# A change to a kernel

A Trainium2 kernel in raw Bass. Each change is traced through the code before it is run; then its result is given, and at the end why.

## The inputs

From the reference program:

~~~python
D_MODEL = 1024
BATCH = 1
SEQ = 256
DEPTH = 2
CHUNK = 64
Q_BLOCK = 128
MLA_HEADS = 8
MLA_NOPE = 64
MLA_ROPE = 32
MLA_V = 64
Q_LORA = 384
KV_LORA = 256
ROPE_THETA = 10000.0
SB_HEADS = 8
SB_DIM = 64
C_HEADS = 16
C_DIM = 64
LEFT_CHUNKS = 8
BAND = (LEFT_CHUNKS + 1) * CHUNK
REL_CLIP = 256
D_FF = -(-8 * D_MODEL // (3 * 256)) * 256
EVEN_IN = Q_LORA + KV_LORA + MLA_ROPE + 3 * SB_HEADS * SB_DIM
MIX_EVEN = MLA_HEADS * MLA_V + SB_HEADS * SB_DIM
MIX_ODD = C_HEADS * C_DIM
N_EVEN = (DEPTH + 1) // 2
N_ODD = DEPTH // 2
RMS_EPS = 1e-6
DEPTH_2 = 1
HEAD_DIM = 64
W_BR = D_MODEL // 2
N_BRANCH = 3
H_A = W_BR // HEAD_DIM
MOBA_BLOCK = 256
MOBA_TOPK = 3
MOBA_QCHUNK = 32
DIL_PAIRS = ((128, 1), (512, 4), (2048, 16))
N_DIL = len(DIL_PAIRS)
H_B = W_BR // HEAD_DIM
DIL_QCHUNK = 64
H_C = W_BR // HEAD_DIM
KV_C = 2
SWA_WINDOW = 128
N_BUCKETS = 32
REL_MAX_DIST = 2048
H_TOT = H_A + N_DIL * H_B + H_C
OFF_A = 0
OFF_B = H_A
OFF_C = H_A + N_DIL * H_B
EPS = 1e-6
def setup_inputs(seed=0):
    out = dict(first_inputs(seed))
    for name, value in second_inputs(seed + 1).items():
        if name != "x":
            out[name + "_2"] = value
    return out
def setup_inputs(seed=0):
    import zlib
    import numpy as np
    out = dict(_drawn_inputs(seed))
    spreads = {}
    factors = {'ev_g_cq': 8.0,
     'ev_g_ckv': 6.355,
     'od_rel_bias': 4.66,
     'ln_g_2': 8.0,
     'qk_g_2': 8.0,
     'sinks_2': 189.834,
     'rel_bias_2': 2.863}
    for name, (base, spread) in spreads.items():
        noise = np.random.default_rng([zlib.crc32(name.encode()), seed]).standard_normal(out[name].shape)
        drawn = base * np.exp(spread * noise) if base else spread * noise
        out[name] = __import__('jax').numpy.asarray(drawn.astype(out[name].dtype))
    for name, factor in factors.items():
        out[name] = (out[name] * factor).astype(out[name].dtype)
    return out
~~~

## The kernel

This version passes the check below. Parts that the changes do not touch are left out, as marked.

~~~python
import math
from contextlib import ExitStack
import numpy as np
import concourse.bass as bass
from concourse import mybir
P = 128
TB = 2
S = TB * P
D = 1024
KT = D // P
FF = 2816
FT = 256
# ... lines 13 to 37 left out
        self.bank = 0
# ... lines 39 to 43 left out
def build_program(nc, x, w_in0, w_uq, w_ukv, w_out0, w_qkv, rel_band, w_out1, w_gate, w_up, w_down, g_final,
# ... lines 45 to 52 left out
    with ctx:
# ... lines 54 to 186 left out
        unit_used = sem("unit_used")
# ... lines 188 to 202 left out
        qkT_done = sem("qkT_done")
        qkT_read = sem("qkT_read")
# ... lines 205 to 351 left out
        def _(pool):
# ... lines 353 to 375 left out
            def windows(rows, first, width, count):
                return bass.AP(rows.tensor, first, [[1, P], [width, count], [1, S]])
            pool.wait_ge(h_ready, 4)
            for g in range(2):
                pool.wait_ge(unit_used, FFN_UNITS[0] + 2 + 8 * g)
# ... lines 381 to 387 left out
            for g in range(2):
                pool.wait_ge(unit_used, FFN_UNITS[1] + 2 + 7 * g)
                pool.dma_start(bias[:, g, :, :], windows(rel_rows, 8 * g * REL, REL, 8)).then_inc(bias_full[g], 16)
            for g in range(2, 4):
                pool.wait_ge(unit_used, FFN_UNITS[1] + 2 + 7 * g)
# ... lines 393 to 423 left out
        def _(pe):
# ... lines 425 to 431 left out
            def half_unit(o, x_hi, x_lo, kts, parts, blk, first, last, inside=None):
# ... lines 433 to 436 left out
                for k, kt in enumerate(kts):
# ... lines 438 to 442 left out
                    mm(o, xh, wh[:, k, :], start=first and k == 0, stop=False)
# ... lines 444 to 448 left out
            def chunk_unit(x_hi, x_lo, kts, width, first, last, between=None, banks=acc[0:2], reads=0, inside=None):
                pe.wait_ge(lo_done, n.unit + 1)
                parts = unit_parts(len(kts), width)
                for blk in range(TB):
                    if between:
                        between(blk)
                    if first and reads is not None:
                        since(pe, acc_read, (n.chunk - reads) * 2 + (blk - 1))
                    done = half_unit(banks[blk][:, 0:width], x_hi, x_lo, kts, parts, blk, first, last,
# ... lines 458 to 460 left out
                done.then_inc(unit_used, 1)
# ... lines 462 to 464 left out
            def first_unit():
# ... lines 466 to 469 left out
                done.then_inc(unit_used, 1)
                n.next_unit()
            def second_unit():
                part_high_first(4, 0, 2, (first_hi, 4), (first_lo, 4))
                done = part_high_first(4, 2, 2, (hi_done, 2), (lo_done, 2))
                done.then_inc(unit_used, 1)
# ... lines 476 to 504 left out
            def proj_half(kts, blk, first, last, ahead=0):
# ... lines 506 to 509 left out
                for k, kt in enumerate(kts):
                    xh, xl = oT_hi[:, kt, tokens(blk)], oT_lo[:, kt, tokens(blk)]
                    for i, (xp, wp) in enumerate(((xh, wh), (xh, wl), (xl, wh))):
                        for half in range(2):
                            done = mm(acc[2 * blk + half][:, :], xp, wp[:, k, 512 * half:512 * half + 512],
                                      start=first and k == 0 and i == 0, stop=last and k == 1 and i == 2)
                if blk == 0 and last:
                    done.then_inc(proj_done, 1)
                if blk == 1:
                    done.then_inc(unit_used, 1)
                    n.next_unit()
            def proj_unit(kts, first, last):
                for blk in range(TB):
                    proj_half(kts, blk, first, last)
# ... lines 524 to 555 left out
            def closing_unit(kt0, ahead=0, norm=None, low=None):
# ... lines 557 to 561 left out
                def columns(bank, blk, cols, first=False):
                    for k, kt in enumerate((kt0, kt0 + 1)):
                        xh, xl = oT_hi[:, kt, tokens(blk)], oT_lo[:, kt, tokens(blk)]
                        for j, (xp, wp) in enumerate(((xh, wh), (xh, wl), (xl, wh))):
                            if low is not None and (blk, k, j) == (0, 0, 2):
                                pe.wait_ge(turned_lo, low)
                            done = mm(bank, xp, wp[:, k, cols], start=first and k == 0 and j == 0, stop=k == 1 and j == 2)
# ... lines 569 to 579 left out
                if norm is None:
                    columns(acc[3][:, 0:256], 1, last_parts[0]).then_inc(proj_done, 1)
                    columns(turn_banks[0][:, 0:256], 1, last_parts[1], first=True).then_inc(unit_used, 1)
                    return
                piece(1, 1).then_inc(unit_used, 1)
# ... lines 585 to 618 left out
                        mm(logit_tile("mla", i // 2)[:, i % 2, cols], qkT[rows, 2, q0:q0 + P], kT_mla[rows, 2, 0:P * blk + P],
                           start=blk == 0, stop=False, skip_group_check=True)
# ... lines 621 to 627 left out
                                done = mm(logit_tile("mla", t)[HD * half:HD * half + HD, j, cols], qkT[rows, t // 2, q0:q0 + HD],
                                          kT_mla[rows, t // 2, k0:k0 + P * blk + P], start=False, stop=True,
                                          skip_group_check=True)
# ... lines 631 to 693 left out
                        v = v_mla[:, blk, c0:c0 + HD] if kind == "mla" else value_columns(t, blk, c0, v_tile)
# ... lines 695 to 874 left out
            def halves(x_hi, x_lo, kts, width, first, last, between, banks=acc[0:2], reads=0, inside=None):
# ... lines 876 to 878 left out
                chunk_unit(x_hi, x_lo, kts, width, first, last, run, banks, reads, inside)
# ... lines 880 to 882 left out
            def output_piece(kt0, i, blk, halves=(0, 1), first=False, last=False, low=None):
# ... lines 884 to 887 left out
                for k, kt in enumerate((kt0, kt0 + 1)):
                    xh, xl = oT_hi[:, kt, tokens(blk)], oT_lo[:, kt, tokens(blk)]
                    for j, (xp, wp) in enumerate(((xh, wh), (xh, wl), (xl, wh))):
                        if low is not None and (k, j) == (0, 2):
                            pe.wait_ge(out_read, low)
                        for half in halves:
                            done = mm(acc[2 * blk + half][:, :], xp, wp[:, k, 512 * half:512 * half + 512],
                                      start=first and k == 0 and j == 0, stop=last and k == 1 and j == 2)
                return done
            def band_mixer():
# ... lines 898 to 927 left out
                output_piece(0, 0, 1, first=True)
                probs(6)()
                pe.wait_ge(acc_read, copied + 12)
                output_piece(0, 0, 0, first=True).then_inc(unit_used, 1)
                probs(7)()
                output_piece(2, 1, 0)
                pe.wait_ge(prT_act, pair0 + 6)
                pe.wait_ge(prT_dve, pair0 + 6)
                for t in range(4, 8):
                    vals(t)()
                output_piece(2, 1, 1).then_inc(unit_used, 1)
                pe.wait_ge(out_read, pair0 + 6)
                output_piece(4, 2, 0)
                output_piece(4, 2, 1).then_inc(unit_used, 1)
                n.pair = pair0 + 8
                pe.wait_ge(out_read, n.pair)
                closing_unit(6, 3, FFN1)
            def first_mixer():
                def stick_turns(t0, copied):
                    def run():
                        pe.wait_ge(acc_read, copied)
                        if t0:
                            pe.wait_ge(turned_lo, n.bank)
                        for j in range(2):
                            turn_tokens(t0 + j, (side_banks if t0 else turn_banks)[j])
                    return run
                def sb_logits(t):
                    return lambda: logits("sb", t, 0, 0)
                def sb_probs(t):
                    return lambda: turn_probs("sb", t, 0)
                def sb_values(t):
                    def run():
                        pe.wait_ge(acc_read, 10)
                        values("sb", t, 0)
                    return run
                def all_turned():
                    pe.wait_ge(prT_act, 4)
                    pe.wait_ge(prT_dve, 4)
                def turn_cq():
                    pe.wait_ge(acc_read, 4)
                    turn(lambda k, blk: cq[:, blk, P * k:P * k + P], 3, side_banks)
                def turn_ckv():
                    pe.wait_ge(acc_read, 8)
                    pe.wait_ge(qkT_read, 3)
                    turn(lambda k, blk: ckv[:, blk, P * k:P * k + P], 2, side_banks)
                def turn_queries():
                    pe.wait_ge(qk_ready, 1)
                    pe.wait_ge(logit_read, 4)
                    for i in range(2):
                        turn_two(q_nope, 2 * i, mla_banks[i])
                def turn_keys():
                    pe.wait_ge(qkT_read, 4 + 1)
                    pe.wait_ge(acc_read, 16)
                    turn_two(k_nope, 0, mla_banks[3])
                    pe.wait_ge(qkT_read, 4 + 2)
                    turn_rope(k_rope, 1, mla_banks[4])
                order = (4, 6, 0, 2)
                def out_piece(i, blk, halves=(0, 1), first=False, last=False, low=None):
                    return output_piece(order[i], i, blk, halves, first, last, low)
                none = ()
                first_unit()
                second_unit()
                n.chunk = n.chunk + 1
                halves(uT_hi, uT_lo, range(4), 384, True, False, (none, none), acc[2:4], None, stick_turns(0, 2))
                halves(uT_hi, uT_lo, range(4, 8), 384, False, True, ((sb_logits(0), sb_logits(1)), none), acc[2:4], None)
                chunk_of(512, none, none, (turn_cq,), (sb_probs(0),), reads=1)
                chunk_of(288, (sb_probs(1),), (stick_turns(2, 6),), none, (sb_logits(2), sb_logits(3)))
                chunk_of(512, none, none, (turn_ckv,), none)
                pe.wait_ge(turned_lo, n.bank - 1)
                halves(oT_hi, oT_lo, range(3), 384, True, True, (none, none))
                halves(oT_hi, oT_lo, range(3), 384, True, True, ((sb_probs(2),), none))
                pe.wait_ge(turned_lo, n.bank)
                halves(uT_hi, uT_lo, range(2), 512, True, True, ((sb_probs(3),), none))
                halves(uT_hi, uT_lo, range(2), 512, True, True,
                       ((all_turned, sb_values(0), sb_values(1), sb_values(2), sb_values(3)), (turn_queries,)))
                turn_rope(q_rope, 2, mla_banks[2])
                turn_keys()
                pe.wait_ge(lo_done, n.unit + 1)
                pe.wait_ge(out_read, 2)
                pe.wait_ge(qkT_read, 4 + 3)
                out_piece(0, 1, first=True)
                pe.wait_ge(acc_read, 18)
                turn_two(k_nope, 2, mla_banks[5])
# ... lines 1011 to 1021 stand in the diff
                out_piece(1, 1, (0,))
                turn_probs("mla", 1, 4)
                out_piece(1, 1, (1,)).then_inc(unit_used, 1)
                values("mla", 0, 4)
                values("mla", 1, 4)
                turn_probs("mla", 2, 4)
                pe.wait_ge(out_hi, 6)
                out_piece(2, 0, low=6)
                values("mla", 2, 4)
                turn_probs("mla", 3, 4)
                out_piece(2, 1, (0,))
                values("mla", 3, 4)
                out_piece(2, 1, (1,)).then_inc(unit_used, 1)
                n.pair = 8
                pe.wait_ge(out_read, 8)
                closing_unit(2, 3, FFN0)
            def swiglu(norm):
                n0, b0 = n.written, n.bank
                def step_unit(c, k0):
                    pe.wait_ge(lo_done, n.unit + 1)
                    step_ps = turn_ps if isinstance(c, int) and c == 0 else pair_ps
                    if k0 == 0 and not (isinstance(c, int) and c < 2):
                        pe.wait_ge(u_ready, n0 + c)
                    parts = unit_parts(4, 2 * FT)
                    for blk in range(TB):
                        done = half_unit(step_ps[:, blk, :], uT_hi, uT_lo, range(k0, k0 + 4), parts, blk,
                                         k0 == 0, k0 == 4)
                    done.then_inc(unit_used, 1)
                    n.next_unit()
                def turn_hidden(c):
                    pe.wait_ge(u_ready, n0 + c + 1)
                    since(pe, turned_lo, b0 + c)
                    turn(lambda k, blk: hid[:, blk, P * k:P * k + P], 2, turn_banks)
                def down(c, first, last):
                    pe.wait_ge(turned_lo, b0 + c + 1)
                    proj_unit((0, 1), first, last)
                def step(c, first):
                    step_unit(c, 0)
                    turn_hidden(c - 1)
                    step_unit(c, 4)
                    down(c - 1, first, False)
                def last_step(c):
                    step_unit(c, 0)
                    turn_hidden(c - 1)
                    step_unit(c, 4)
                    pe.wait_ge(turned_lo, b0 + c)
                    proj_half((0, 1), 0, False, False)
                    wh, wl = [w[:, n.slot, :].rearrange("p (k c) -> p k c", k=2) for w in (w_hi, w_lo)]
                    for k in range(2):
                        if k == 1:
                            turn_hidden(c)
                        xh, xl = oT_hi[:, k, tokens(1)], oT_lo[:, k, tokens(1)]
                        for xp, wp in ((xh, wh), (xh, wl), (xl, wh)):
                            for half in range(2):
                                done = mm(acc[2 + half][:, :], xp, wp[:, k, 512 * half:512 * half + 512],
                                          start=False, stop=False)
                    done.then_inc(unit_used, 1)
                    n.next_unit()
                step_unit(0, 0)
                step_unit(0, 4)
                step(1, True)
                u0 = n.unit
                with pe.Fori(2, NF - 1) as c:
                    n.unit = u0 + (c - 2) * 3
                    step(c, False)
                n.unit = u0 + 3 * (NF - 3)
                last_step(NF - 1)
                pe.wait_ge(turned_hi, b0 + NF)
                n.written, n.bank = n0 + NF, b0 + NF
                closing_unit(2, norm=norm, low=b0 + NF)
            turn_input()
            first_mixer()
            swiglu(MIX1)
            band_mixer()
            swiglu(LN2)
            first_group()
            project_and_attend("last", 36, 5, v_tiles[0], None, 3)
            project_and_attend("last", 42, 7, v_tiles[1], v_tiles[0], classes=True)
            project_and_attend_classes((512, 512, 512), 48, v_tiles[0], v_tiles[1], 9, classes=True)
            project_and_attend_classes((512, 512, 256), 54, v_tiles[1])
# ... lines 1102 to 1139 left out
        def _(act):
# ... lines 1141 to 1153 left out
            def round_unit(ahead=2, width=UNIT):
                slot = (n.slot + ahead) % RING
                act.wait_ge(raw_full[slot], raw_target(n, ahead))
                since(act, unit_used, n.unit + ahead - (RING - 1))
# ... lines 1158 to 1215 left out
            def copy_block(blk, copies):
                if blk == 0:
                    act.wait_ge(blk0_done, n.chunk + 1)
                else:
                    act.wait_ge(unit_used, n.unit)
# ... lines 1221 to 1365 left out
            def gates_and_attend(chunks, kind, head0, gains, after_gates, branch_turned):
# ... lines 1367 to 1372 left out
                def first():
                    exponentiate(kind, 0, pair0, head0)
                later = chunks[0](first)
# ... lines 1376 to 1634 left out
            def swiglu():
                n0, b0 = n.written, n.bank
                def gate(c):
                    act.wait_ge(unit_used, n.unit)
# ... lines 1639 to 1785 left out
        def _(dve):
# ... lines 1787 to 1842 left out
            def add_quarter(i, unit=0):
# ... lines 1844 to 1846 left out
                else:
                    dve.wait_ge(unit_used, n.unit + unit)
# ... lines 1849 to 1925 left out
            def normalise(kind, t, pair0):
                dve.wait_ge(prob_done, pair0 + (t + 1))
                link(v.reciprocal(rtotal[:, t % 2, :, :], total8[:, :, 2 * (t % 4):2 * (t % 4) + 2]))
                for blk in range(TB):
                    for j in range(2):
                        pr = probs_of(kind, t)[:, j, key_cols(blk)[0]]
                        done = v.tensor_scalar_mul(pr, pr, rtotal[:, t % 2, blk, j:j + 1])
                done.then_inc(normed, 1)
# ... lines 1934 to 1958 left out
            def band_mixer():
# ... lines 1960 to 1964 left out
                def norm(t):
                    normalise("band", t, pair0)
# ... lines 1967 to 2080 left out
            def gates_and_attend(kind, head0, bias_of, full, gate, first, weights, turned_split):
# ... lines 2082 to 2095 left out
                first()
# ... lines 2097 to 2105 left out
                n.pair = pair0 + 4
            def head_sums():
                n.squares = n.squares + 1
                dve.wait_ge(squared, n.squares)
                n.sums = n.sums + 1
                v.tensor_reduce(stat[:, 0, :], square[:, :, :].rearrange("p b (n d) -> p (b n) d", d=HD),
                                op=ALU.add, axis=AX.X).then_inc(summed, 1)
            def head_norm(i):
                def run():
                    dve.wait_ge(summed, n.sums)
                    sharpen(stat[:, 0, :], stat[:, 1, :], stat[:, 2, :], stat[:, 3, :], HD)
                    q = qkv[:, i, :, :].rearrange("p b (n d) -> p (b n) d", d=HD)
                    v.tensor_tensor(q, q, stat[:, 2, :].unsqueeze(2).broadcast_to([P, 16, HD]), ALU.mult)\
                        .then_inc(qk_ready, 1)
                    n.qk = n.qk + 1
                    dve.wait_ge(qk_ready, n.qk)
                return run
            n.sums, n.qk = 0, 0
            def rotate(x, t, rows, out):
                c, s = [cs[:, :, i, :].unsqueeze(2).broadcast_to([P, TB, rows, 32]) for i in range(2)]
                v.tensor_tensor(t[:, :, :, 0:16], x[:, :, :, 16:32], s[:, :, :, 0:16], ALU.mult)
                link(v.tensor_tensor(t[:, :, :, 16:32], x[:, :, :, 0:16], s[:, :, :, 16:32], ALU.mult))
                link(v.tensor_tensor(x, x, c, ALU.mult))
                return out(t)
            def first_mixer():
                def key_turns():
                    x = k_rot[:, :, :].unsqueeze(2)
                    def out(t):
                        for blk in range(TB):
                            done = v.tensor_tensor(k_rope[:, blk, :, :], x[:, blk, :, :].broadcast_to([P, 4, 32]),
                                                   t[:, blk, :, :].broadcast_to([P, 4, 32]), ALU.add)
                        link(done)
                    rotate(x, rot_t[:, :, 0:1, :], 1, out)
                def query_turns():
                    dve.wait_ge(acc_read, 14)
                    x = q_rope
                    rotate(x, rot_t, 8, lambda t: v.tensor_tensor(x, x, t, ALU.add).then_inc(qk_ready, 1))
                slot_step(1536)
                dve.wait_ge(consts, CONSTS)
                dve.wait_ge(eps_set, 2)
                slot_step()
                stick_odds(0)
                stick_odds(1)
                slot_step()
                stick_left(0)
                stick_weights(0)
                slot_step(1152)
                stick_left(1)
                stick_weights(1)
                slot_step(1152)
                split_banks(oT_hi, oT_lo, 0, 3, side_banks, CQ)
                copy_probs(0, 0, "sb")
                copy_probs(1, 0, "sb")
                slot_step()
                stick_odds(2)
                stick_odds(3)
                slot_step()
                stick_left(2)
                stick_weights(2)
                slot_step(1152)
                stick_left(3)
                stick_weights(3)
                split_banks(uT_hi, uT_lo, 0, 2, side_banks, CKV)
                slot_step(1152)
                latent_scales()
                dve.wait_ge(rel_stored, 16 * 3)
                key_turns()
                slot_step(1024)
                copy_probs(2, 0, "sb")
                slot_step(1024)
                query_turns()
                copy_probs(3, 0, "sb")
                slot_step()
                two_outputs("sb", 0, 0, 4)
                slot_step()
                two_outputs("sb", 2, 0, 4)
                slot_step()
                mask = lambda t, cols: m_chunk[:, back(cols)].unsqueeze(1).broadcast_to(
                    [P, 2, cols.stop - cols.start])
                scores("mla", 0, 4, mask)
# ... lines 2186 to 2196 stand in the diff
                normalise("mla", 2, 4)
                outputs("mla", 0, 4, 0)
                outputs("mla", 1, 4, 0)
                copy_probs(2, 4, "mla")
                normalise("mla", 3, 4)
                slot_step()
                copy_probs(3, 4, "mla")
                outputs("mla", 2, 4, 0)
                outputs("mla", 3, 4, 0)
                slot_step()
                n.pair = 8
                n.qk = 1
            def swiglu(norm):
                n0, b0, e0 = n.handed, n.bank, n.exps
                def gate(c):
                    dve.wait_ge(gate_exp, e0 + c + 1)
                    step_ps = turn_ps if isinstance(c, int) and c == 0 else pair_ps
                    gate_ps, up_ps = step_ps[:, :, 0:FT], step_ps[:, :, FT:2 * FT]
                    for blk in range(TB):
                        done = v.scalar_tensor_tensor(hid_g[:, blk, :], gate_ps[:, blk, :],
                                                      norms[:, norm, 7, blk:blk + 1], hid_e[:, blk, :],
                                                      ALU.mult, ALU.mult)
                    link(done)
                    since(dve, turned, b0 + c)
                    v.tensor_tensor(hid, up_ps, hid_g, ALU.mult).then_inc(u_ready, 1)
                def split_hidden(c, kt=0):
                    dve.wait_ge(turned_hi, b0 + c + 1)
                    lo, hi = [t[:, kt:kt + 2, :].rearrange("p k t -> p (k t)") for t in (oT_lo, oT_hi)]
                    v.tensor_tensor(lo, turn_ps[:, 0, :], hi.bitcast(f32), ALU.subtract).then_inc(turned_lo, 1)
                def step(c):
                    slot_step()
                    split_hidden(c - 1)
                    slot_step()
                    gate(c)
                    slot_step()
                slot_step()
                slot_step()
                gate(0)
                step(1)
                u0, own0 = n.unit, own[0]
                with dve.Fori(2, NF - 1) as c:
                    n.unit = u0 + (c - 2) * 3
                    own[0] = own0 + (c - 2)
                    step(c)
                n.unit, own[0] = u0 + 3 * (NF - 3), own0 + NF - 3
                slot_step()
                split_hidden(NF - 2)
                slot_step()
                gate(NF - 1)
                split_hidden(NF - 1, 2)
                slot_step()
                n.handed, n.bank, n.exps = n0 + NF, b0 + NF, e0 + NF
            def part_of(unit, k0, m, hi, count, lo):
                c = slice(512 * k0, 512 * (k0 + m))
                dve.wait_ge(hi, count)
                v.tensor_tensor(w_lo[:, unit, c], w_raw[:, unit, c], w_hi[:, unit, c].bitcast(f32), ALU.subtract)\
                    .then_inc(lo, 1)
            def input_part(i):
                bank, kt0, m = input_banks[i]
                split_banks(uT_hi, uT_lo, kt0, m, [bank], MIX0)
            dve.wait_ge(gains_full, 16)
            ln2, final = [gain_T[:, GAIN_COL[i]:GAIN_COL[i] + KT] for i in (LN2, FINAL)]
            v.tensor_tensor(ln2, ln2, final, ALU.mult).then_inc(gains_merged, 1)
            input_part(0)
            part_of(0, 0, 1, first_hi, 1, first_lo)
            input_part(1)
            part_of(0, 1, 1, first_hi, 2, first_lo)
            input_part(2)
            part_of(0, 2, 1, first_hi, 3, first_lo)
            part_of(0, 3, 1, hi_done, 1, lo_done)
            input_part(3)
            part_of(1, 0, 2, first_hi, 4, first_lo)
            input_part(4)
            part_of(1, 2, 2, hi_done, 2, lo_done)
            slot_step(1536)
            row_scales(MIX0, D)
            first_mixer()
            stream_norm(FFN0)
            swiglu(FFN0)
            stream_norm(MIX1)
# ... lines 2277 to 2419 left out
            dve.wait_ge(unit_used, n.unit)
# ... lines 2421 to 2427 left out
def bucket_runs():
    bucket = distance_buckets()
    first = P - 1
    assert (bucket[0:first] == 0).all() and (bucket[first:first + 16] == np.arange(16)).all()
    runs, c = [(0, first, 0, 1), (first, first + 16, 0, 16)], first + 16
# ... lines 2433 to 2459 left out
def kernel(**inputs):
# ... lines 2461 to 2464 left out
    first = {"w_in0": "ev_w_in", "w_uq": "ev_w_uq", "w_ukv": "ev_w_ukv",
# ... lines 2466 to 2468 left out
    arrays = {k: np.ascontiguousarray(inputs[v])[0] for k, v in first.items()}
# ... lines 2470 to 2483 left out
~~~

## The check

Each version is built for the chip and then run in the instruction-level simulator with its race detector on. The run must end, and the outputs must be finite and agree with the reference within bounds. A version can fail by a data race, a semaphore race, a deadlock, NaN or inf, wrong values, a read of memory that it has not written, or a refusal by the build. The simulator fills memory that was never written with NaN and refuses most reads of bytes that still belong to an earlier tile.

## Change 1, to the kernel above

~~~diff
--- before.py
+++ after.py
@@ -1011,11 +1011,10 @@
                 pe.wait_ge(qkT_read, 4 + 5)
                 pe.wait_ge(out_read, 4)
                 latent_logits(0, 4)
-                out_piece(0, 0, (0,), first=True)
+                out_piece(0, 0, first=True).then_inc(unit_used, 1)
                 pe.wait_ge(qkT_read, 4 + 6)
                 pe.wait_ge(logit_read, 4 + 2)
                 latent_logits(1, 4)
-                out_piece(0, 0, (1,), first=True).then_inc(unit_used, 1)
                 out_piece(1, 0)
                 pe.wait_ge(logit_read, 8)
                 turn_probs("mla", 0, 4)
@@ -2186,11 +2185,11 @@
                 scores("mla", 1, 4, mask)
                 tops("mla", 0, 4)
                 tops("mla", 1, 4)
+                normalise("mla", 0, 4)
                 scores("mla", 2, 4, mask)
                 scores("mla", 3, 4, mask)
-                normalise("mla", 0, 4)
+                normalise("mla", 1, 4)
                 tops("mla", 2, 4)
-                normalise("mla", 1, 4)
                 copy_probs(0, 4, "mla")
                 tops("mla", 3, 4)
                 copy_probs(1, 4, "mla")
~~~

### Trace

1. The hunks in order.
   - PE, `first_mixer`: `out_piece(0, 0)` no longer runs as half 0, then waits and `latent_logits(1, 4)`, then half 1. Both halves now precede `pe.wait_ge(qkT_read, 4 + 6)`. This touches `acc[0]`, `acc[1]`, `unit_used` and the weight slot.
   - DVE, `first_mixer`: `normalise("mla", 0, 4)` moves ahead of `scores` 2 and 3, and `normalise("mla", 1, 4)` moves ahead of `tops` 2. This touches `rtotal`, the probabilities, `prob_done` and `normed`.

2. Which banks does the moved piece write? `output_piece` writes `acc[2 * blk + half]`. With blk 0, half 0 is `acc[0]` and half 1 is `acc[1]`. With `first=True`, the matmul at k=0, j=0 has `start` set, so it overwrites the bank. The 512 fp32 columns fill a whole 2 KiB bank. Before the change, the `acc[1]` write stood after `qkT_read >= 10` and `logit_read >= 6`; now it stands after `qkT_read >= 9`, `out_read >= 4` and `acc_read >= 18`.

3. Did `acc[1]` need `acc_read`? The last 512-wide chunk uses the default `banks=acc[0:2]`, and `pe.wait_ge(acc_read, 18)` stands before `turn_two(k_nope, 2, mla_banks[5])`. The chunk's copies are therefore out of `acc[0]` and `acc[1]`, and that use closes.

4. What does the tenth `qkT_read` mark? The turns run in order: `turn_queries` into `mla_banks[0]` and `[1]` (reads 5, 6), `q_rope` into `[2]` (7), `k_nope, 0` into `[3]` (8), `k_rope` into `[4]` (9), and `k_nope, 2` into `[5]` (10). `qkT_read >= 10` therefore says that `mla_banks[5]` has been evacuated. The new order writes `acc[1]` without that knowledge. Is `mla_banks[5]` the same bank?

5. The definition of `mla_banks` is left out, so its place is sought from printed uses.
   - `latent_logits` forms `logit_tile("mla", i // 2)` and reads K slot `t // 2`. A call covers two tiles: `latent_logits(0, 4)` covers t=0,1 and the second covers t=2,3. This agrees with the waits `logit_read` 4+2 and then 8.
   - Each tile has two heads, with widths `P * blk + P` of 128 and 256: 2 x 384 = 768 fp32 columns, or 3072 bytes, more than one 2 KiB bank. Two tiles occupy at least four banks in bank-bounded pieces.
   - The Trainium skill gives PSUM eight banks per partition. `acc` takes four. `out_piece(0, 1, first=True)` has already put live partial sums in `acc[2]` and `acc[3]`.

6. `latent_logits(0, 4)` runs with only `qkT_read >= 9` known. In the passing kernel it cannot overwrite the bank still awaiting read 10, so `mla_banks[5]` is outside the four logit banks. It also cannot be `acc[2]` or `acc[3]`, which hold output sums. That leaves `acc[0]` or `acc[1]`. The passing kernel writes `acc[0]` after count 9 and `acc[1]` only after count 10, so `acc[1]` is the place consistent with it.

7. Follow the new PE stream: the transpose of `k_nope` goes into `acc[1]`, then the count-9 wait, `latent_logits(0, 4)`, and matmuls with `start` into `acc[1]`. The reader copying `acc[1]` into `kT_mla` posts `qkT_read` 10 afterward. Count 9 only says that `k_rope` was read. The logit matmuls add time but no ordering. Lines 884-887, at the head of `output_piece`, are left out; nothing printed there supplies the count. The skill says a TensorE write and another engine's access to one bank and quadrant can collide, and that engines are independent without a semaphore. The finding is an unordered write against a read, with `kT_mla` slot 1 at risk.

8. Is the early `unit_used` safe? Blk 1 of this unit was issued before blk 0, and matmuls complete in program order. The increment sits on the unit's last matmul, so the slot is finished with.

9. Can the DVE move deadlock? `normalise` 0 waits `prob_done >= 5`, fed by `tops` 0, already issued. PE's wait for `logit_read >= 6` comes from `scores` 0 and 1, also already issued. `normalise` 1 needs `prob_done >= 6` after `tops` 1. `rtotal[:, t % 2]` alternates, t=0 then t=1, with the same order of normalisations. The printed lines show no cycle; the ACT order is left out.

10. The DVE half looks sound. The PE half removes the only printed wait separating the last key turn's reader from the overwrite of `acc[1]`. The forecast is a race on that PSUM bank, met before any numerical comparison. The residual doubt is the inferred bank assignment.

Verdict before the run: it fails with a data race (chance of passing: 7 in 100).

### Result

The version failed with a data race.

~~~text
PsumBankConflict: PSUM bank conflict (core 0): PE WRITE(acc1) and the earlier Activation READ(acc1) both use PSUM bank 1, partitions 0-31, and nothing orders them: the earlier instruction is Activation instruction #107 and engine PE is only synchronized with Activation instructions through #105.
Prior Instruction I-5050 : ACT Activation wait:S[qkT_done]>=10 out=[dt.float32@bias_set+4864:[[8192, 128], [1, 512]]] in=[dt.float32@acc1_set:[[512, 128], [1, 512]], 0, 1, 0] func=ActivationFunctionType.Copy  update:S[qkT_read]++1
Current Instruction I-1072 :  PE Matmult out=[dt.float32@acc1_set:[[512, 128], [1, 512]]] in=[dt.float32r@w_hi_set+4608:[[6144, 128], [1, 512]], dt.float32r@oT_hi_set+1024:[[2048, 128], [1, 128]]] start_tensor_calc=True stop_tensor_calc=False tile_size=(128, 128) tile_position=(0, 0) 
~~~

## Trying a fix

Step 7 found this fault: PE's `acc1` write (I-1072) is ordered only through Activation #105, while the read (#107, I-5050) posts the tenth `qkT_read`. The repair must put `qkT_read >= 4 + 6` before the whole `out_piece(0, 0)`, still ahead of `latent_logits(1, 4)`.

~~~diff
--- before.py
+++ after.py
@@ -1012,6 +1012,6 @@
                 pe.wait_ge(out_read, 4)
                 latent_logits(0, 4)
+                pe.wait_ge(qkT_read, 4 + 6)
                 out_piece(0, 0, first=True).then_inc(unit_used, 1)
-                pe.wait_ge(qkT_read, 4 + 6)
                 pe.wait_ge(logit_read, 4 + 2)
                 latent_logits(1, 4)
~~~

The tenth `qkT_read` is posted by the very Activation read named, so both halves now follow it. Its turn is issued earlier on PE, and the old order also waited for it before `unit_used`, so the wait adds no cycle. `unit_used` still precedes the second logits, on the unit's last matmul. The remaining risk is the earlier `normalise` 0: if left-out Activation work before its exponentials needs `scores` 2 or 3, a hidden deadlock appears. Chance of passing: 87 in 100.

The patched version passed the check.

The pass confirms that the wait cures the race: the tenth read now precedes both halves, still ahead of `latent_logits(1, 4)`. The try's "must put `qkT_read >= 4 + 6` before the whole `out_piece(0, 0)`" is too strong: only half 1, which writes `acc[1]`, needs the count. The patch holds half 0 back as well, although its bank `acc[0]` did not need the wait. No deadlock appeared from the DVE move, though no run tested that hunk alone. The patched version was not run on a chip. Another place for the wait is between the two halves, with the piece split as it was before the change; that was not run.

## Why change 1 failed

The deciding rule comes from the message and from the Trainium skill's page "PSUM — Partial Sum Buffer": two engines on one bank and quadrant need ordering. By that page, a TensorE write overlapping a ScalarE read raises `PSUM_COLLISION` and corrupts reads on a chip. Nothing here excludes the overlap. Before the change, half 0 ran ahead of the wait and touched only `acc[0]`, and half 1 stood below it.

The trace in hindsight. The forecast was right, and steps 4, 6 and 7 reached the reported pair.

Step 5's "Two tiles occupy at least four banks" does not follow from the byte count alone: 2 x 3072 = 6144 bytes, and the pieces of 1 KiB and 2 KiB per tile could be packed into three 2 KiB banks; the definition of `logit_tile` is left out.

Step 6 took that count into its elimination, so "That leaves `acc[0]` or `acc[1]`" does not follow from the printed lines alone: with four banks in `acc`, it needs the logits to take the other four of the eight. Its choice of `acc[1]` therefore rested on the left-out `mla_banks` and on where the passing kernel placed half 1; the message confirms it.

The result also confirms step 4's count of ten. It settles nothing about step 9's view of the DVE move, but the patched version keeps that move, and it passed the check.

To carry over. When a matmul is moved above a semaphore wait, list the PSUM banks that it writes, and check that the waits still ahead of it cover the earlier accesses of other engines to each bank. Two halves of one piece can need different counts.
